# A change to a kernel

A Trainium2 kernel in Tile for eight cores. Each change is traced through the code before it is run; then its result is given, and at the end why.

## The inputs

From the reference program:

~~~python
D_MODEL = 1024
BATCH = 1
SEQ = 1024
DEPTH = 2
N_MIXERS = 2
A_HEADS = 8
A_HEAD_DIM = 128
A_WIDTH = A_HEADS * A_HEAD_DIM
A_KV_LATENT = 256
IDX_HEADS = 8
IDX_DIM = 64
TOPK_MAX = 256
Q_BLOCK = 128
A_IN_COLS = A_WIDTH + A_KV_LATENT + IDX_HEADS * IDX_DIM + IDX_DIM + IDX_HEADS + A_WIDTH
B_HEADS = 4
B_WIDTH = 2 * D_MODEL
B_V_DIM = B_WIDTH // B_HEADS
B_QK_DIM = B_V_DIM // 2
B_QK_COLS = 2 * B_HEADS * B_QK_DIM
CONV_WIDTH = 4
CHUNK = 64
B_IN_COLS = B_QK_COLS + B_WIDTH + 2 * B_HEADS + B_WIDTH + B_WIDTH
N_A_LAYERS = (DEPTH + 1) // 2
N_B_LAYERS = DEPTH // 2
DEEPNORM_ALPHA = (2 * DEPTH) ** 0.25
DEEPNORM_BETA = (8 * DEPTH) ** -0.25
NORM_EPS = 1e-5
kernel_name = "dsa_mlstm_interleaved_deepnorm"
_drawn_inputs = setup_float32
def setup_float32(seed: int = 0) -> dict:
    key = jax.random.key(0)
    ks = jax.random.split(key, 20)
    f32 = jnp.float32
    def nrm(k, shape, scale):
        return jax.random.normal(k, shape, f32) * scale
    nA, nB = N_A_LAYERS, N_B_LAYERS
    return {
        "x": nrm(ks[0], (BATCH, SEQ, D_MODEL), 1.0),
        "a_w_in": nrm(ks[1], (nA, D_MODEL, A_IN_COLS), D_MODEL ** -0.5),
        "a_kv_norm_g": 1.0 + nrm(ks[2], (nA, A_KV_LATENT), 0.02),
        "a_w_uk": nrm(ks[3], (nA, A_HEADS, A_HEAD_DIM, A_KV_LATENT), A_KV_LATENT ** -0.5),
        "a_w_uv": nrm(ks[4], (nA, A_HEADS, A_KV_LATENT, A_HEAD_DIM), A_KV_LATENT ** -0.5),
        "a_w_out": nrm(ks[5], (nA, A_WIDTH, D_MODEL), A_WIDTH ** -0.5 * DEEPNORM_BETA),
        "a_ln_g": 1.0 + nrm(ks[6], (nA, D_MODEL), 0.02),
        "a_ln_b": nrm(ks[7], (nA, D_MODEL), 0.02),
        "b_w_in": nrm(ks[8], (nB, D_MODEL, B_IN_COLS), D_MODEL ** -0.5),
        "b_i_bias": nrm(ks[9], (nB, B_HEADS), 0.1),
        "b_f_bias": jnp.linspace(3.0, 6.0, B_HEADS, dtype=f32)[None, :] + nrm(ks[10], (nB, B_HEADS), 0.1),
        "b_conv_w": nrm(ks[11], (nB, CONV_WIDTH, B_QK_COLS), CONV_WIDTH ** -0.5),
        "b_conv_b": nrm(ks[12], (nB, B_QK_COLS), 0.02),
        "b_head_norm_g": 1.0 + nrm(ks[13], (nB, B_HEADS, B_V_DIM), 0.02),
        "b_w_out": nrm(ks[14], (nB, B_WIDTH, D_MODEL), B_WIDTH ** -0.5 * DEEPNORM_BETA),
        "b_ln_g": 1.0 + nrm(ks[15], (nB, D_MODEL), 0.02),
        "b_ln_b": nrm(ks[16], (nB, D_MODEL), 0.02),
    }
def setup_float32(seed=0):
    import zlib
    import numpy as np
    out = dict(_drawn_inputs(seed))
    spreads = {}
    factors = {'a_kv_norm_g': 8.0,
     'a_ln_g': 2.698,
     'b_i_bias': 200.0,
     'b_conv_b': 47.271,
     'b_head_norm_g': 85.546,
     'b_ln_g': 23.449,
     'b_ln_b': 23.425,
     'a_ln_b': 3.792}
    for name, (base, spread) in spreads.items():
        noise = np.random.default_rng([zlib.crc32(name.encode()), seed]).standard_normal(out[name].shape)
        drawn = base * np.exp(spread * noise) if base else spread * noise
        out[name] = __import__('jax').numpy.asarray(drawn.astype(out[name].dtype))
    for name, factor in factors.items():
        out[name] = (out[name] * factor).astype(out[name].dtype)
    return out
def setup_inputs():
    return {k: jnp.asarray(v).astype(jnp.bfloat16) for k, v in setup_float32(0).items()}
~~~

## The kernel

This version passes the check below. Parts that the changes do not touch are left out, as marked.

~~~python
import numpy as np
import concourse.bass as bass
import concourse.tile as tile
from concourse import mybir
from concourse.libnrt import PhysicalAddress, get_dma_mask_from_physical, logical_to_physical_core_id
BF = mybir.dt.bfloat16
F32 = mybir.dt.float32
ACT = mybir.ActivationFunctionType
ALU = mybir.AluOpType
AX = mybir.AxisListType
CORES = ("core_a", "core_b", "hbm")
GROUPS = [list(range(8))]
NR = 13
BIG = float(2**22)
ALPHA = float(4**0.25)
EPS = 1e-5
V0, I0, F0, O0, Z0 = 2048, 4096, 4100, 4104, 6152
def input_shard_spec():
    return {
        "x": (None, CORES, None),
    }
def core_of_chip(arm, rank, engines):
    logical = arm.logical - arm.logical % 8 + rank
    phys = logical_to_physical_core_id(logical, arm.node_id_4, trn_type="TRN2")
    pa = PhysicalAddress.from_phys(phys, node_id=arm.node_id_4)
    mask = get_dma_mask_from_physical(arm.pa.phys, phys)
    some, left = 0, engines
    for b in range(16):
        if left and mask >> b & 1:
            some |= 1 << b
            left -= 1
    return dict(pid=pa.pnc, routing_id=pa.rid, dma_engine_mask=some)
def kernel(tc, ins, outs):
    nc = tc.nc
    V, S, P, T = nc.vector, nc.scalar, nc.gpsimd, nc.tensor
    out = outs[0]
    pid = nc.sync.partition_id()
    tok = nc.inline_tensor(np.arange(1024, dtype=np.float32).reshape(1024, 1), name="tokidx")
    pick = np.zeros((8, 4, 128), np.float32)
    for r in range(8):
        pick[r, r // 2] = 1.0
    pick = nc.inline_tensor(pick.reshape(32, 128), name="pick")
# ... lines 43 to 47 left out
    ):
        def ps1(shape, dt=F32):
            return pp.tile(shape, dt, name="ps1", tag="ps1", bufs=4)
        def ps2(shape, dt=F32):
            return pp.tile(shape, dt, name="ps2", tag="ps2", bufs=2)
        def rsqrt(dst, src, scale, shape, eps=EPS):
            tmp = kp.tile(shape, F32, name="rsq_t", tag="rsq_t")
            a = V.tensor_scalar(tmp[:], src, scale, eps, ALU.mult, ALU.add)
            return a, P.tensor_tensor(dst, tmp[:], mhalf[:, 0 : shape[1]], ALU.pow)
        def after(load, trig):
            tc.add_manual_dep(load.ins, trig.ins.name,
                              mybir.DependencyInfo(mybir.DependencyClass.Sync, mybir.DependencyReason.DATA),
                              reason="keeps the queues free for the exchange")
        def behind(inst, first):
            tc.add_manual_dep(inst.ins, first.ins.name,
                              mybir.DependencyInfo(mybir.DependencyClass.NoSync, mybir.DependencyReason.DATA),
                              reason="issue order")
        x_bf = sp.tile([128, 1024], BF, name="x_bf")
        nc.sync.dma_start(x_bf[:], ins["x"][0])
        awin = ins["a_w_in"][0].rearrange("(k p) n -> p k n", p=128)
        bwin = ins["b_w_in"][0].rearrange("(k p) n -> p k n", p=128)
        w_k = wp.tile([128, 8, 128], BF, name="w_k")
        nc.scalar.dma_start(w_k[:, :, 0:64], awin[:, :, 1792:1856])
        w_ix = wp.tile([128, 8, 648], BF, name="w_ix")
# ... lines 72 to 74 left out
        w_c = wp.tile([128, 8, 256], BF, name="w_c")
        nc.scalar.dma_start(w_c[:], awin[:, :, 1024:1280])
        tcol = sp.tile([128, 1], F32, name="tcol")
        nc.sync.dma_start(tcol[:], tok[bass.ds(pid * 128, 128), :])
        kvg = sp.tile([128, 256], BF, name="kvg")
        nc.sync.dma_start(kvg[:], ins["a_kv_norm_g"][0].partition_broadcast(128))
        hd = pid // 2
        idf = sp.tile([128, 128], F32, name="idf")
        P.memset(idf[:], 0.0)
        P.affine_select(out=idf[:], in_=idf[:], compare_op=ALU.not_equal, fill=1.0, base=0,
                        pattern=[[-1, 128]], channel_multiplier=1)
        idb = sp.tile([128, 128], BF, name="idb")
        V.tensor_copy(idb[:], idf[:])
        third = sp.tile([128, NR], F32, name="third")
        for r in range(NR):
            P.memset(third[:, r : r + 1], float(3.0 ** -(r + 1)))
        thirds = sp.tile([128, 2], F32, name="thirds")
        P.memset(thirds[:, 0:1], 1.0 / 3)
        P.memset(thirds[:, 1:2], 2.0 / 3)
        most = sp.tile([128, 2], F32, name="most")
        P.memset(most[:, 0:1], 1024.0 - 256)
        P.memset(most[:, 1:2], 1024.0 - 2 * 256)
        mhalf = sp.tile([128, 8], F32, name="mhalf")
        P.memset(mhalf[:], -0.5)
        def keep_warm(n, first=None):
            pwm = ps1([128, 512])
            for i in range(n):
                mm = T.matmul(pwm[:], warm[:, 0:128], warm[:], start=True, stop=True)
                if first and i == 0:
                    after(mm, first)
        warm = sp.tile([128, 512], BF, name="warm")
        V.memset(warm[:], 0.0)
        pe_first = []
        def pe_order(mm):
            if pe_first:
                behind(mm, pe_first[-1])
            pe_first.append(mm)
        pwm = ps2([128, 1024])
        def spin(n):
            for i in range(n):
                pe_order(T.matmul(pwm[:, 0:512], warm[:, 0:128], warm[:], start=True, stop=True))
        spin(9)
        xT = sp.tile([128, 8, 128], BF, name="xT")
        pt = ps1([128, 8, 128], BF)
        for k in range(8):
            pe_order(T.transpose(pt[:, k, :], x_bf[:, k * 128 : (k + 1) * 128], idb[:]))
        V.tensor_copy(xT[:], pt[:])
        spin(2)
        ksend = sp.tile([128, 256], BF, name="ksend")
        kall = sp.tile([128, 8, 256], BF, name="kall")
        pk = ps1([128, 128])
        for k in range(8):
            pe_order(T.matmul(pk[:], w_k[:, k, :], xT[:, k, :], start=k == 0, stop=k == 7))
        V.tensor_copy(ksend[:, 0:128], pk[:])
        k_split = V.tensor_tensor(ksend[:, 128:256], pk[:], ksend[:, 0:128], ALU.subtract)
        with tc.collective(replica_groups=GROUPS, shared_outs=[kall[:]], sems=1, stream="k") as cc:
            inc = cc.remote_dma_broadcast_einops(kall[:], ksend[:], remote_sem=cc.sems[0],
                                                 repeat="R p f -> S p R f")
            cc.wait_inc(cc.sems[0], inc, acquire=[kall[:]])
        k_trig = cc.last_trigger
        w_uk = wp.tile([128, 8, 256], BF, name="w_uk")
        after(nc.sync.dma_start(w_uk[:], ins["a_w_uk"][0].rearrange("h d c -> d h c")), k_trig)
        w_uv = wp.tile([128, 8, 2, 128], BF, name="w_uv")
        for d, e in ((0, 6), (2, 0)):
            m = 2 if d == 0 else 6
            after(nc.sync.dma_start(w_uv[:, d : d + m], ins["a_w_uv"][0, e : e + m].rearrange("h (a p) d -> p h a d", p=128)), k_trig)
        w_q = wp.tile([128, 8, 1024], BF, name="w_q")
        after(nc.sync.dma_start(w_q[:], awin[:, :, 0:1024]), k_trig)
        for h in range(6, 8):
            P.tensor_scalar(w_uk[:, h, :], w_uk[:, h, :], float(2.0 ** (h + 1)), None, ALU.mult)
        iot = kp.tile([128, 1024], F32, name="iot", tag="rl")
        P.iota(iot[:], pattern=[[1, 1024]], base=0, channel_multiplier=0,
               allow_small_or_imprecise_dtypes=True)
        dist = kp.tile([128, 1024], F32, name="dist", tag="L")
        step = sp.tile([128, NR, 2], F32, name="step")
        for i in range(2):
            P.tensor_scalar(step[:, :, i], third[:], -2.0 * (1 + i) / 3, None, ALU.mult)
        P.memset(step[:, NR - 1, 0:1], -(3.0 ** -NR))
        P.memset(step[:, NR - 1, 1:2], 0.0)
        behind(V.tensor_scalar(dist[:], iot[:], tcol[:], None, ALU.subtract), k_split)
        cmask = sp.tile([128, 1024], F32, name="cmask")
        V.tensor_scalar(cmask[:], dist[:], 0.0, -1e30, ALU.is_gt, ALU.mult)
        dneg = sp.tile([128, 1024], F32, name="dneg")
        V.tensor_scalar(dneg[:], dist[:], float(128**0.5), BIG, ALU.mult, ALU.subtract)
        qs = sp.tile([128, 8, 128], BF, name="qs")
        qt = kp.tile([128, 2, 2, 128], BF, name="qt", tag="PT")
        qe = qs[:].rearrange("p (h o) t -> p o h t", o=2)
        def head_cols(dst, c):
            for k in range(8):
                pe_order(T.matmul(dst, w_ix[:, k, c : c + 128], xT[:, k, :], start=k == 0, stop=k == 7))
        for g in range(2):
            pa = ps1([128, 2, 128])
            pb = ps1([128, 4, 128])
            for i in range(2):
                head_cols(pa[:, i, :], 64 + (2 * g + i) * 128)
# ... lines 170 to 172 left out
            V.tensor_copy(qe[0:64, 0, s_], pa[0:64])
            S.copy(qt[64:128, g], pb[64:128, 0:2])
            V.tensor_tensor(qe[64:128, 0, s_], pb[64:128, 0:2], qt[64:128, g], ALU.subtract)
            S.copy(qt[0:64, g], pb[0:64, 1:3])
            V.tensor_tensor(qe[0:64, 1, s_], pb[0:64, 1:3], qt[0:64, g], ALU.subtract)
            S.copy(qe[64:128, 1, s_], pa[64:128])
            if g == 0:
                pw = ps1([128, 8])
                for k in range(8):
                    pe_order(T.matmul(pw[:], xT[:, k, :], w_ix[:, k, 640:648], start=k == 0, stop=k == 7))
                wi = sp.tile([128, 8], F32, name="wi")
                V.tensor_copy(wi[:], pw[:])
        pc = ps1([128, 256])
        for k in range(8):
            pe_order(T.matmul(pc[:], xT[:, k, :], w_c[:, k, :], start=k == 0, stop=k == 7))
        csq = kp.tile([128, 256], F32, name="csq", tag="hsq")
        cssq = sp.tile([128, 1], F32, name="cssq")
        S.activation(csq[:], pc[:], ACT.Square, accum_out=cssq[:])
        crs = sp.tile([128, 1], F32, name="crs")
        rsqrt(crs[:], cssq[:], 1.0 / 256, [128, 1])
        csend = sp.tile([128, 512], BF, name="csend")
        call = sp.tile([128, 8, 256], BF, name="call", tag="call")
        V.scalar_tensor_tensor(csend[:, 0:256], pc[:], crs[:], kvg[:], ALU.mult, ALU.mult)
        def load_oz(dst, c, trig=None):
            ld = nc.sync.dma_start(dst[:, :, 0:256], bwin[:, :, O0 + c * 256 : O0 + c * 256 + 256])
            ld2 = nc.sync.dma_start(dst[:, :, 256:512], bwin[:, :, Z0 + c * 256 : Z0 + c * 256 + 256])
            if trig:
                after(ld, trig)
                after(ld2, trig)
        sc = sp.tile([128, 1024], F32, name="sc")
        for h in range(8):
            px = ps2([128, 1024])
            for n in range(2):
                for j in range(2):
                    pe_order(T.matmul(px[:, n * 512 : (n + 1) * 512], qs[:, h, :],
                                      kall[:, n * 4 : n * 4 + 4, j * 128 : j * 128 + 128], start=j == 0, stop=j == 1))
            if h == 0:
                sc2 = sp.tile([128, 1024], F32, name="sc2", tag="zs")
            rl = kp.tile([128, 1024], F32, name="rl", tag="rl")
            S.activation(rl[:], px[:], ACT.Relu)
            if h == 1:
                V.tensor_scalar(sc2[:], rl[:], wi[:, 1:2], None, ALU.mult)
            else:
                acc = sc2 if h % 2 else sc
                V.scalar_tensor_tensor(acc[:], rl[:], wi[:, h : h + 1], acc[:] if h else cmask[:], ALU.mult, ALU.add)
            if h == 2:
                pt = ps1([128, 2, 128], BF)
                for a in range(2):
                    pe_order(T.transpose(pt[:, a, :], csend[:, a * 128 : (a + 1) * 128], idb[:]))
                V.tensor_copy(csend[:, 256:512], pt[:])
                with tc.collective(replica_groups=GROUPS, shared_outs=[call[:]], sems=1, stream="c") as cc:
                    inc = cc.remote_dma_broadcast_einops(call[:], csend[:, 256:512], remote_sem=cc.sems[0],
                                                         repeat="R p f -> S p R f")
                    cc.wait_inc(cc.sems[0], inc, acquire=[call[:]])
                c_trig = cc.last_trigger
                def late(dst, src):
                    after(nc.sync.dma_start(dst, src), c_trig)
        vsend = sp.tile([128, 2, 512], BF, name="vsend", tag="x1s")
        vall = [wp.tile([128, 8, 512], BF, name="vall0", tag="w_ix"), sp.tile([128, 8, 512], BF, name="vall1", tag="qkT")]
        for g in range(2):
            pv = ps1([128, 512])
            for a in range(2):
                pe_order(T.matmul(pv[:], csend[:, 256 + a * 128 : 384 + a * 128], w_uv[:, g * 4 : g * 4 + 4, a, :], start=a == 0, stop=a == 1))
            S.copy(vsend[:, g], pv[:])
            with tc.collective(replica_groups=GROUPS, shared_outs=[vall[g][:]], sems=1, stream="v%d" % g) as cc:
                inc = cc.remote_dma_broadcast_einops(vall[g][:], vsend[:, g], remote_sem=cc.sems[0],
                                                     repeat="R p f -> S p R f")
                cc.wait_inc(cc.sems[0], inc, acquire=[vall[g][:]])
        w_z = wp.tile([128, 8, 1024], BF, name="w_z")
        late(w_z[:], awin[:, :, 1864:2888])
        w_ao = wp.tile([128, 8, 1024], BF, name="w_ao")
        late(w_ao[:], ins["a_w_out"][0].rearrange("(k p) n -> p k n", p=128))
        alg = sp.tile([128, 1024], BF, name="alg")
        late(alg[:], ins["a_ln_g"][0].partition_broadcast(128))
        alb = sp.tile([128, 1024], BF, name="alb")
        late(alb[:], ins["a_ln_b"][0].partition_broadcast(128))
        w_g = wp.tile([128, 8, 68], BF, name="w_g")
        P.memset(w_g[:], 0.0)
        late(w_g[:, :, 0:4], bwin[:, :, I0 : I0 + 4])
        late(w_g[:, :, 64:68], bwin[:, :, F0 : F0 + 4])
        qko = hd * 256 + (pid % 2) * 1024
        w_qk = wp.tile([128, 8, 256], BF, name="w_qk")
        late(w_qk[:], bwin[:, :, bass.ds(qko, 256)])
        cw = sp.tile([128, 2, 4], BF, name="cw")
        cb = sp.tile([128, 2], BF, name="cb")
        for b in range(2):
            late(cw[:, b, :], ins["b_conv_w"][0, :, bass.ds(qko + b * 128, 128)].rearrange("j p -> p j"))
            late(cb[:, b : b + 1], ins["b_conv_b"][0, bass.ds(qko + b * 128, 128)].rearrange("(p o) -> p o", o=1))
        gb = sp.tile([68, 1], BF, name="gb")
        P.memset(gb[:], 0.0)
        late(gb[0:4], ins["b_i_bias"][0].rearrange("(p o) -> p o", o=1))
        late(gb[64:68], ins["b_f_bias"][0].rearrange("(p o) -> p o", o=1))
        mine = sp.tile([4, 128], F32, name="mine")
        late(mine[:], pick[bass.ds(pid * 4, 4), :])
        w_v = wp.tile([128, 8, 256], BF, name="w_v", tag="w_c")
        late(w_v[:], bwin[:, :, bass.ds(pid * 256 + V0, 256)])
        hng = sp.tile([128, 2048], BF, name="hng")
        late(hng[:], ins["b_head_norm_g"][0].rearrange("h v -> (h v)").partition_broadcast(128))
        w_oz = {}
        qh = sp.tile([128, 8, 128], BF, name="qh")
        qlat = sp.tile([128, 2, 8, 128], BF, name="qlat")
        zc = kp.tile([128, 1024], F32, name="zc", tag="L")
        tz = kp.tile([128, 1024], F32, name="tz", tag="L")
        zs = sp.tile([128, 1024], F32, name="zs", tag="zs")
        Sall = [None, None]
        act_line = []
        def act_order(op):
            if act_line:
                behind(op, act_line[-1])
            act_line.append(op)
        cols = [slice(0, 512), slice(512, 1024)]
        psq, psz, pss = [None], [None, None], {}
        def pe_q():
            psq[0] = ps2([128, 8, 128])
            for h in range(8):
                for k in range(8):
                    pe_order(T.matmul(psq[0][:, h, :], w_q[:, k, h * 128 : (h + 1) * 128], xT[:, k, :], start=k == 0, stop=k == 7))
        def ev_q(n):
            act_order(S.copy(qh[:, n * 4 : n * 4 + 4], psq[0][:, n * 4 : n * 4 + 4]))
        psl = [None, None]
        def pe_lat(a):
            psl[a] = ps2([128, 8, 128])
            for h in range(8):
                pe_order(T.matmul(psl[a][:, h, :], w_uk[:, h, a * 128 : (a + 1) * 128], qh[:, h, :], start=True, stop=True))
        def ev_lat(a):
            act_order(S.copy(qlat[:, a], psl[a][:]))
        def pe_z(n):
            psz[n] = ps1([128, 512])
            for k in range(8):
                pe_order(T.matmul(psz[n][:], xT[:, k, :], w_z[:, k, cols[n]], start=k == 0, stop=k == 7))
        def ev_tz(n):
            act_order(S.activation(tz[:, cols[n]], psz[n][:], ACT.Tanh, scale=0.5))
        def ev_zc(n):
            act_order(S.activation(zc[:, cols[n]], psz[n][:], ACT.Copy, scale=0.5))
        z_ops = []
        for i in range(8):
            for b, op in ((0, ALU.mult), (1, ALU.add)):
                z_ops.append((slice(i * 128, i * 128 + 128), b, op))
        def z_piece():
            c, b, op = z_ops.pop(0)
            return P.tensor_tensor(zs[:, c], zs[:, c] if b else tz[:, c], zc[:, c], op)
        def pe_s(h):
            pss[h] = ps2([128, 1024])
            for n in range(2):
                for a in range(2):
                    pe_order(T.matmul(pss[h][:, n * 512 : (n + 1) * 512], qlat[:, a, h, :],
                                      call[:, n * 4 : n * 4 + 4, a * 128 : a * 128 + 128], start=a == 0, stop=a == 1))
            Sv[h] = pss[h][:]
        def ev_s(h):
            if h % 4 == 0:
                Sall[h // 4] = wp.tile([128, 4, 1024], F32, name="Sall%d" % (h // 4), tag=("w_q", "w_z")[h // 4])
            act_order(S.activation(Sall[h // 4][:, h % 4, :], pss[h][:], ACT.Copy, scale=float(2.0 ** (h + 1))))
            Sv[h] = Sall[h // 4][:, h % 4, :]
        plan = {
            0: [(ev_q, 0)],
            1: [(ev_q, 1), (pe_lat, 0), (pe_lat, 1)],
            2: [(ev_lat, 0), (pe_z, 0)],
            3: [(ev_lat, 1), (pe_s, 0), (pe_z, 1), (pe_s, 1)],
            5: [(ev_tz, 0)],
            6: [(ev_s, 0), (pe_s, 2)],
            7: [(ev_zc, 0)],
            8: [(ev_tz, 1)],
            9: [(ev_s, 1), (pe_s, 3)],
            10: [(ev_zc, 1)],
            11: [(ev_s, 2), (pe_s, 4)],
            12: [(ev_s, 3), (pe_s, 5)],
        }
        Sv = {}
        smax = sp.tile([128, 1], F32, name="smax")
        lo = sp.tile([128, 1], F32, name="lo")
        eq0 = sp.tile([128, 256], F32, name="eq0", tag="eq")
        junk = sp.tile([128, 1024], BF, name="junk")
        junk2 = sp.tile([128, 1024], BF, name="junk2")
        V.tensor_tensor_reduce(sc[:], sc2[:], sc[:], 1.0, -3e38, ALU.add, ALU.max, smax[:])
        V.tensor_scalar(eq0[:], sc[:, 0:256], -1e29, None, ALU.max, ALU.min, accum_out=lo[:])
        pe_q()
        rng = sp.tile([128, 1], F32, name="rng")
        V.tensor_tensor(rng[:], smax[:], lo[:], ALU.subtract)
        tn = kp.tile([128, 2], F32, name="tn", tag="tn")
        V.scalar_tensor_tensor(tn[:], thirds[:], rng[:], lo[:].to_broadcast([128, 2]), ALU.mult, ALU.add)
        wn = sp.tile([128, NR], F32, name="wn")
        P.tensor_scalar(wn[:], third[:], rng[:], None, ALU.mult)
        steps = sp.tile([128, NR, 2], F32, name="steps")
        P.tensor_scalar(steps[:], step[:], rng[:], None, ALU.mult)
        for r in range(NR):
            cc2 = kp.tile([128, 2], F32, name="cc2", tag="cc2")
            act_order(S.activation(junk2[:], sc[:], ACT.Sign, bias=tn[:, 1:2], scale=-1.0, accum_out=cc2[:, 1:2]))
            for f, arg in plan.get(r, []):
                f(arg)
            count = V.tensor_scalar(junk[:], sc[:], tn[:, 0:1], None, ALU.is_lt, ALU.add, accum_out=cc2[:, 0:1])
            bn = kp.tile([128, 2], F32, name="bn", tag="bn")
            base = V.tensor_tensor(bn[:], tn[:] if r < NR - 1 else tn[:, 0:1].to_broadcast([128, 2]), steps[:, r, :], ALU.add)
            behind(base, count)
            for i in range({8: 2, 9: 3, 10: 3, 11: 3}.get(r, 0)):
                z_piece()
            g2 = kp.tile([128, 2], F32, name="g2", tag="g2")
            kk = kp.tile([128, 1], F32, name="kk", tag="kk")
            behind(V.scalar_tensor_tensor(g2[:], cc2[:], 0.0, most[:], ALU.add, ALU.is_le, accum_out=kk[:]), base)
            tn = kp.tile([128, 2], F32, name="tn", tag="tn")
            V.scalar_tensor_tensor(tn[:], kk[:].to_broadcast([128, 2]), wn[:, r : r + 1], bn[:], ALU.mult, ALU.add)
        lo, hi = tn[:, 0:1], tn[:, 1:2]
        ge = kp.tile([128, 1024], F32, name="rl", tag="rl")
        nhi = sp.tile([128, 1], F32, name="nhi")
        V.tensor_scalar(ge[:], sc[:], hi, None, ALU.is_ge)
        need = sp.tile([128, 1], F32, name="need")
        geb = sp.tile([128, 1024], F32, name="geb", tag="geb")
        act_order(S.activation(geb[:], ge[:], ACT.Copy, scale=BIG))
        ev_s(4)
        pe_s(6)
        act_order(S.activation(junk2[:], ge[:], ACT.Copy, accum_out=nhi[:]))
        ev_s(5)
        pe_s(7)
        eq = sp.tile([128, 1024], F32, name="eq")
        V.scalar_tensor_tensor(eq[:], sc[:], lo, ge[:], ALU.is_ge, ALU.subtract)
        sel0 = P.tensor_tensor(dneg[:], geb[:], dneg[:], ALU.add)
        while z_ops:
            behind(z_piece(), sel0)
        cum = kp.tile([128, 1024], F32, name="rl", tag="rl")
        V.tensor_scalar(need[:], nhi[:], -1.0, 256.0, ALU.mult, ALU.add)
        sel = V.tensor_tensor_scan(cum[:], eq[:], cmask[:], 0.0, ALU.add, ALU.max)
        V.scalar_tensor_tensor(eq[:], cum[:], need[:], eq[:], ALU.is_le, ALU.mult)
        sel_end = V.scalar_tensor_tensor(dneg[:], eq[:], BIG, dneg[:], ALU.mult, ALU.add)
        ga = sp.tile([128, 1024], BF, name="ga")
        def att_p(h):
            L = kp.tile([128, 1024], F32, name="L", tag="L")
            nm = kp.tile([128, 1], F32, name="nm", tag="nm")
            V.tensor_tensor_reduce(L[:], Sv[h], dneg[:], -float(2.0 ** -(h + 1) * 128**-0.5), 3e38, ALU.add, ALU.min, nm[:])
            Pb = kp.tile([128, 1024], BF, name="Pb", tag="Pb")
            sm = kp.tile([128, 1], F32, name="sm", tag="sm", bufs=4)
            S.activation(Pb[:], L[:], ACT.Exp, bias=nm[:], scale=-1.0, accum_out=sm[:])
            return Pb, sm
        def att_t(i, Pb):
            pt = ps1([128, 8, 128], BF)
            for b in range(8):
                T.transpose(pt[:, b, :], Pb[:, b * 128 : (b + 1) * 128], idb[:])
            PT = kp.tile([128, 8, 128], BF, name="PT", tag="PT")
            if i % 2 == 0:
                V.tensor_copy(PT[:], pt[:])
            else:
                S.copy(PT[:], pt[:])
            return PT
        def att_o(i, PT, sm):
            h = order[i]
            po = ps1([128, 128])
            for b in range(8):
                T.matmul(po[:], PT[:, b, :], vall[i // 4][:, b, i % 4 * 128 : i % 4 * 128 + 128], start=b == 0, stop=b == 7)
            rs = kp.tile([128, 1], F32, name="rs", tag="rs")
            V.reciprocal(rs[:], sm[:])
            V.scalar_tensor_tensor(ga[:, h * 128 : (h + 1) * 128], po[:], rs[:], zs[:, h * 128 : (h + 1) * 128], ALU.mult, ALU.mult)
        gT = sp.tile([128, 8, 128], BF, name="gT")
        py = [None]
        def att_y(i, h):
            pt = ps1([128, 128], BF)
            T.transpose(pt[:], ga[:, h * 128 : (h + 1) * 128], idb[:])
            if i % 2:
                V.tensor_copy(gT[:, h, :], pt[:])
            else:
                S.copy(gT[:, h, :], pt[:])
            if i == 0:
                py[:] = [ps2([128, 1024])[:, 0:512] for n in range(2)]
            for n in range(2):
                T.matmul(py[n], gT[:, h, :], w_ao[:, h, n * 512 : (n + 1) * 512], start=i == 0, stop=i == 7)
        st = {}
        order = [6, 7, 0, 1, 2, 3, 4, 5]
# ... lines 437 to 445 left out
        w_oz4 = wp.tile([128, 8, 512], BF, name="w_oz4", tag="w_ix")
# ... lines 447 to 449 left out
        for g in range(2):
            w4 = wp.tile([128, 2, 8, 512], BF, name="w_ozs%d" % g, tag=("w_q", "w_z")[g])
            w_ozs.append(w4)
            for j in range(2):
                w_oz[g * 2 + j] = w4[:, j]
                load_oz(w4[:, j], g * 2 + j)
        def layer_stats(res, base, pys, pre, rg, g):
            cs = [slice(0, 512), slice(512, 1024)]
            sm = sp.tile([128, 2], F32, name=pre + "sum")
            ms = sp.tile([128, 4], F32, name=pre + "means")
            vs = sp.tile([128, 2], F32, name=pre + "var")
            sq = kp.tile([128, 1024], F32, name="rl", tag="rl")
            a0 = V.scalar_tensor_tensor(res[:, cs[0]], base[:, cs[0]], ALPHA, pys[0], ALU.mult, ALU.add, accum_out=sm[:, 0:1])
            a1 = V.tensor_scalar(ms[:, 0:1], sm[:, 0:1], -1.0 / (512 * 32), None, ALU.mult)
            S.activation(sq[:, cs[0]], res[:, cs[0]], ACT.Square, bias=ms[:, 0:1], scale=1.0 / 32, accum_out=vs[:, 0:1])
# ... lines 465 to 471 left out
            v1_ = sp.tile([128, 1], F32, name=pre + "v")
            vv = V.tensor_scalar(v1_[:], vs[:, 0:1], vs[:, 1:2], ms[:, 3:4], ALU.add, ALU.subtract)
            behind(vv, r0)
            rstd = sp.tile([128, 1], F32, name=pre + "rstd")
# ... lines 476 to 480 left out
        res = sp.tile([128, 1024], F32, name="res")
        rg = sp.tile([128, 1024], F32, name="rg")
        rstd = layer_stats(res, x_bf, py, "a", rg, alg)
        x1b = sp.tile([128, 1024], BF, name="x1b", tag="ga")
        x1s = sp.tile([128, 8, 128], BF, name="x1s", tag="x1s")
        xa = wp.tile([128, 2, 8, 4, 128], BF, name="xa", tag="w_ao")
        for j in range(2):
# ... lines 488 to 493 left out
            with tc.collective(replica_groups=GROUPS, shared_outs=[xa[:, j]], sems=1, stream="x%d" % j) as cc:
                inc = cc.remote_dma_broadcast_einops(xa[:, j].rearrange("p r k t -> p r (k t)"),
                                                     x1s[:, j * 4 : j * 4 + 4, :].rearrange("p k t -> p (k t)"),
                                                     remote_sem=cc.sems[0], repeat="R p f -> S p R f")
                cc.wait_inc(cc.sems[0], inc, acquire=[xa[:, j]])
        def xat(k, tb, n=1):
            if n == 1:
                return xa[:, k // 4, tb, k % 4, :]
            return xa[:, k // 4, tb : tb + n, k % 4, :]
        gsend = sp.tile([128, 128], BF, name="gsend")
        P.memset(gsend[:], 0.0)
        gall = sp.tile([128, 8, 128], BF, name="gall", tag="call")
# ... lines 506 to 508 left out
        gbf = sp.tile([68, 1], F32, name="gbf")
        behind(V.tensor_copy(gbf[0:4], gb[0:4]), sel_end)
        behind(V.tensor_scalar(gbf[64:68], gb[64:68], -1.0, None, ALU.mult), sel_end)
        gl = sp.tile([68, 128], F32, name="gl")
# ... lines 513 to 517 left out
        with tc.collective(replica_groups=GROUPS, shared_outs=[gall[:]], sems=1, stream="g") as cc:
            inc = cc.remote_dma_broadcast_einops(gall[:], gsend[:], remote_sem=cc.sems[0],
                                                 repeat="R p f -> S p R f")
            cc.wait_inc(cc.sems[0], inc, acquire=[gall[:]])
        g_trig = cc.last_trigger
        x1 = sp.tile([128, 1024], F32, name="x1", tag="res")
        V.scalar_tensor_tensor(x1[:], rg[:], rstd[:], alb[:], ALU.mult, ALU.add)
        blg = sp.tile([128, 1024], BF, name="blg", tag="alg")
        after(nc.sync.dma_start(blg[:], ins["b_ln_g"][0].partition_broadcast(128)), g_trig)
        blb = sp.tile([128, 1024], BF, name="blb", tag="alb")
        after(nc.sync.dma_start(blb[:], ins["b_ln_b"][0].partition_broadcast(128)), g_trig)
        bwo = ins["b_w_out"][0].rearrange("(k p) n -> p k n", p=128)
        G = [sp.tile([128, 4, 256], F32, name="G%d" % i, tag=("geb", "dneg")[i]) for i in range(2)]
        def gate_mm(c, px, ks):
            return [T.matmul(px[:], x1s[:, k, :], w_oz[c][:, k, :], start=k == 0, stop=k == 7) for k in ks]
        def out_gate(c, first=None, px=None):
# ... lines 534 to 538 left out
            th = kp.tile([128, 512], F32, name="thoz", tag="thoz")
            S.activation(th[:], px[:], ACT.Tanh, scale=0.5)
            g1 = kp.tile([128, 256], F32, name="g1", tag="g1")
# ... lines 542 to 550 left out
        zero = sp.tile([128, 1], F32, name="zero")
        P.memset(zero[:], 0.0)
        mineb = sp.tile([128, 2, 128], BF, name="mineb")
# ... lines 554 to 556 left out
        nB = sp.tile([128, 1024], F32, name="nB", tag="cmask")
        arow = sp.tile([128, 1024], F32, name="arow", tag="sc")
        Mb = sp.tile([128, 1024], F32, name="Mb", tag="rg")
        c8 = sp.tile([8, 3, 128], F32, name="c8")
        acol = sp.tile([128, 8], F32, name="acol")
        floor = sp.tile([128, 8], F32, name="floor")
        Md = wp.tile([128, 8, 128], F32, name="Md", tag="w_uv")
        def gate_pick(g):
            out_ = []
            for n in range(2):
                pg = ps1([128, 512])
                pe_chain(T.matmul(pg[:], mineb[:, g, :], gall[:, n * 4 : n * 4 + 4, :], start=True, stop=True))
                out_.append(pg)
            return out_
        def gate_rows(pf):
            for n in range(2):
                c = slice(n * 512, n * 512 + 512)
                chain(V.tensor_tensor_scan(nB[:, c], pf[n][:], zero[:].to_broadcast([128, 512]),
                                           nB[:, 511:512] if n else 0.0, ALU.add, ALU.add))
        def gate_i(pi, first):
            for n in range(2):
                behind(S.copy(arow[:, n * 512 : n * 512 + 512], pi[n][:]), first)
        def gate_a():
            for n in range(2):
                c = slice(n * 512, n * 512 + 512)
                P.tensor_tensor(arow[:, c], arow[:, c], nB[:, c], ALU.add)
        def to_col(i, row):
            nc.sync.dma_start(c8[:, i, :], row[0:1, :].rearrange("o (a t) -> o a t", a=8))
        def gate_cols():
            pcl = ps1([128, 8])
            T.matmul(pcl[:], c8[:, 0, :], idf[0:8, 0:8], start=True, stop=True)
            V.tensor_copy(acol[:], pcl[:])
        def floor_cols():
            pcl = ps1([128, 8])
            pe_s_order(T.matmul(pcl[:], c8[:, 1, :], idf[0:8, 0:8], start=True, stop=True))
            S.activation(floor[:], pcl[:], ACT.Exp)
        line = []
        def chain(inst):
            if line:
                behind(inst, line[-1])
            line.append(inst)
        dm = sp.tile([128, 128], F32, name="dm")
        P.memset(dm[:], 0.0)
        P.affine_select(out=dm[:], in_=dm[:], compare_op=ALU.is_ge, fill=1e30, base=0,
                        pattern=[[1, 128]], channel_multiplier=-1)
        cwf = sp.tile([128, 2, 4], F32, name="cwf")
        behind(V.tensor_copy(cwf[:], cw[:]), sel_end)
        cbf = sp.tile([128, 2], F32, name="cbf")
        behind(V.tensor_copy(cbf[:], cb[:]), sel_end)
        qk1 = sp.tile([128, 2, 1024], BF, name="qk1", tag="qlat")
        qkT = sp.tile([128, 4, 1024], BF, name="qkT", tag="qkT")
        pqk = [ps2([128, 1024]) for b in range(2)]
        pe_line = []
        def pe_chain(mm):
            if pe_line:
                behind(mm, pe_line[-1])
            pe_line.append(mm)
        def project(b, j):
            for n in range(2):
                for k in range(j * 4, j * 4 + 4):
                    pe_chain(T.matmul(pqk[b][:, n * 512 : (n + 1) * 512], w_qk[:, k, b * 128 : (b + 1) * 128],
                                      xat(k, n * 4, 4), start=k == 0, stop=k == 7))
# ... lines 619 to 625 left out
        for b in range(2):
            us.append(kp.tile([128, 1024], F32, name="L", tag="L"))
# ... lines 628 to 630 left out
        def conv_taps(b, taps):
            for j in taps:
                d = 3 - j
                chain(V.scalar_tensor_tensor(us[b][:, d:], pqk[b][:, : 1024 - d], cwf[:, b, j : j + 1], us[b][:, d:], ALU.mult, ALU.add))
        def conv_out(b):
            with tc.collective(replica_groups=GROUPS, shared_outs=[qkT[:, b], qkT[:, b + 2]], sems=1, stream="q%d" % b) as cc:
                for arm in tc.SwitchCoreId([mybir.EngineType.Pool]):
                    r = arm.logical % 8
                    for peer in (r ^ 1, r):
                        cc.remote_dma(qkT[:, r % 2 * 2 + b, :], qk1[:, b, :], remote_sem=cc.sems[0], **core_of_chip(arm, peer, 16))
                cc.wait_inc(cc.sems[0], 32, acquire=[qkT[:, b], qkT[:, b + 2]])
        ths = [kp.tile([128, 1024], F32, name="rl", tag="rl") for b in range(2)]
        conv_taps(0, (0, 1, 2))
# ... lines 644 to 653 left out
        def run_max(a, b):
            chain(V.tensor_tensor_scan(Mb[:, a:b], arow[:, a:b], arow[:, a:b], Mb[:, a - 1 : a] if a else 0.0, ALU.max, ALU.max))
# ... lines 656 to 666 left out
        v1 = sp.tile([128, 8, 257], BF, name="v1", tag="kall")
# ... lines 668 to 676 left out
        w_bo = [wp.tile([128, 8, 1024], BF, name="w_bo0", tag="w_q")[:],
                w_ozs[1][:].rearrange("p j k n -> p (j k n)").rearrange("p (k n) -> p k n", k=8)]
        w_xa = xa[:].rearrange("p a r k t -> p a (r k t)").rearrange("p a (k n) -> p a k n", k=8)
        w_oz7 = sp.tile([128, 8, 512], BF, name="w_oz7", tag="call")
# ... lines 681 to 683 left out
        hs = wp.tile([128, 8, 258], BF, name="hs", tag="w_uk")
        hr = sp.tile([128, 8, 258], BF, name="hr", tag="qlat")
        hq = sp.tile([128, 8], F32, name="hq")
        rda = sp.tile([128, 8], F32, name="rda")
        s_line = []
        def pe_s_order(mm):
            if s_line:
                behind(mm, s_line[-1])
            s_line.append(mm)
        def value(tb):
# ... lines 694 to 696 left out
            rd = kp.tile([128, 2], F32, name="rd", tag="rd")
# ... lines 698 to 701 left out
            sq = kp.tile([128, 256], F32, name="hsq", tag="hsq")
# ... lines 703 to 709 left out
        def decay(sb):
            t0 = sb * 128
            E = kp.tile([128, 1024], F32, name="E", tag=("L", "rl")[sb % 2])
            if sb < 7:
                S.activation(E[:, t0 + 128 :], Mb[:, t0 + 128 :], ACT.Exp, bias=acol[:, sb : sb + 1], scale=-1.0)
            S.activation(E[:, t0 : t0 + 128], Md[:, sb, :], ACT.Exp, bias=acol[:, sb : sb + 1], scale=-1.0)
            Es.append(E)
# ... lines 717 to 719 left out
        def og2_part(i):
            for mm in gate_mm(2, pog, range(4 * i, 4 * i + 4)):
                pe_s_order(mm)
        og2_part(0)
        for sb in range(8):
# ... lines 725 to 732 left out
            pT = sp.tile([128, 1024 - t0], BF, name="pT%d" % sb, tag=("junk", "junk2", "qs", "xT", "qh", "ksend", "ga", "gT")[sb])
# ... lines 734 to 754 left out
        with tc.collective(replica_groups=GROUPS, shared_outs=[hr[:]], sems=1, stream="h") as cc:
            inc = cc.remote_dma_broadcast_einops(hr[:], hs[:], remote_sem=cc.sems[0],
                                                 rearrange="R p S f -> S p R f")
            cc.wait_inc(cc.sems[0], inc, acquire=[hr[:]])
        out_gate(3)
        after(nc.sync.dma_start(w_bo[1][:, 4:8], bwo[:, 12:16]), cc.last_trigger)
        out_gate(4)
        ssq = sp.tile([128, 4], F32, name="ssq")
        V.tensor_reduce(ssq[:], hr[:, :, 256:258].rearrange("p (h j) o -> p h j o", j=2), AX.XY, ALU.add)
        hrs = sp.tile([128, 4], F32, name="hrs")
        hss = sp.tile([128, 4], F32, name="hss")
# ... lines 766 to 770 left out
        hn = sp.tile([128, 4, 512], BF, name="hn", tag="zs")
        hT = sp.tile([128, 16, 128], BF, name="hT", tag="sc")
        py = [ps2([128, 1024])[:, 0:512] for n in range(2)]
# ... lines 774 to 794 left out
        res2 = sp.tile([128, 1024], F32, name="res2", tag="eq")
        rg2 = sp.tile([128, 1024], F32, name="rg2", tag="rg")
        rstd = layer_stats(res2, x1, py, "b", rg2, blg)
        ob = sp.tile([128, 1024], BF, name="ob", tag="x_bf")
        pairs = [(1,), (2, 3), (4, 5), (6, 7)]
        for j in range(2):
# ... lines 801 to 803 left out
            with tc.collective(replica_groups=GROUPS, shared_outs=[oall[:, j]], sems=4, stream="o%d" % j) as cc:
                for arm in tc.SwitchCoreId([mybir.EngineType.Pool]):
# ... lines 806 to 808 left out
                    else:
                        cc.wait_entry_barrier(synchronizes=[oall[:, j]])
                        for i in range(4):
                            cc.wait_inc(cc.sems[i], 8 * len(pairs[i]), acquire=[oall[:, j, pairs[i][0] : pairs[i][-1] + 1, :]])
        for j in range(2):
            c = slice(j * 512, j * 512 + 512)
# ... lines 815 to 819 left out
~~~

## The check

Each version is built for the chip and then run in the instruction-level simulator with its race detector on. The run must end, and the outputs must be finite and agree with the reference within bounds. A version can fail by a data race, a semaphore race, a deadlock, NaN or inf, wrong values, a read of memory that it has not written, or a refusal by the build. The simulator fills memory that was never written with NaN and refuses most reads of bytes that still belong to an earlier tile. Tile gives a tile its slot at its first write; tiles of one tag take their slots in the order in which the code first writes them, while other ready work may be reordered; a deadlock over slots is found when the kernel is built.

## Change 1, to the kernel above

~~~diff
--- before.py
+++ after.py
@@ -182,17 +182,6 @@
                     pe_order(T.matmul(pw[:], xT[:, k, :], w_ix[:, k, 640:648], start=k == 0, stop=k == 7))
                 wi = sp.tile([128, 8], F32, name="wi")
                 V.tensor_copy(wi[:], pw[:])
-        pc = ps1([128, 256])
-        for k in range(8):
-            pe_order(T.matmul(pc[:], xT[:, k, :], w_c[:, k, :], start=k == 0, stop=k == 7))
-        csq = kp.tile([128, 256], F32, name="csq", tag="hsq")
-        cssq = sp.tile([128, 1], F32, name="cssq")
-        S.activation(csq[:], pc[:], ACT.Square, accum_out=cssq[:])
-        crs = sp.tile([128, 1], F32, name="crs")
-        rsqrt(crs[:], cssq[:], 1.0 / 256, [128, 1])
-        csend = sp.tile([128, 512], BF, name="csend")
-        call = sp.tile([128, 8, 256], BF, name="call", tag="call")
-        V.scalar_tensor_tensor(csend[:, 0:256], pc[:], crs[:], kvg[:], ALU.mult, ALU.mult)
         def load_oz(dst, c, trig=None):
             ld = nc.sync.dma_start(dst[:, :, 0:256], bwin[:, :, O0 + c * 256 : O0 + c * 256 + 256])
             ld2 = nc.sync.dma_start(dst[:, :, 256:512], bwin[:, :, Z0 + c * 256 : Z0 + c * 256 + 256])
@@ -206,68 +195,57 @@
                 for j in range(2):
                     pe_order(T.matmul(px[:, n * 512 : (n + 1) * 512], qs[:, h, :],
                                       kall[:, n * 4 : n * 4 + 4, j * 128 : j * 128 + 128], start=j == 0, stop=j == 1))
-            if h == 0:
-                sc2 = sp.tile([128, 1024], F32, name="sc2", tag="zs")
-            rl = kp.tile([128, 1024], F32, name="rl", tag="rl")
+            rl = kp.tile([128, 1024], F32, name="rl", tag="L" if h in (0, 2) else "rl")
             S.activation(rl[:], px[:], ACT.Relu)
             if h == 1:
+                sc2 = sp.tile([128, 1024], F32, name="sc2", tag="zs")
                 V.tensor_scalar(sc2[:], rl[:], wi[:, 1:2], None, ALU.mult)
             else:
-                acc = sc2 if h % 2 else sc
-                V.scalar_tensor_tensor(acc[:], rl[:], wi[:, h : h + 1], acc[:] if h else cmask[:], ALU.mult, ALU.add)
-            if h == 2:
-                pt = ps1([128, 2, 128], BF)
-                for a in range(2):
-                    pe_order(T.transpose(pt[:, a, :], csend[:, a * 128 : (a + 1) * 128], idb[:]))
-                V.tensor_copy(csend[:, 256:512], pt[:])
-                with tc.collective(replica_groups=GROUPS, shared_outs=[call[:]], sems=1, stream="c") as cc:
-                    inc = cc.remote_dma_broadcast_einops(call[:], csend[:, 256:512], remote_sem=cc.sems[0],
-                                                         repeat="R p f -> S p R f")
-                    cc.wait_inc(cc.sems[0], inc, acquire=[call[:]])
-                c_trig = cc.last_trigger
-                def late(dst, src):
-                    after(nc.sync.dma_start(dst, src), c_trig)
+                acc = sc if h in (0, 2, 5, 7) else sc2
+                (P if h in (0, 2) else V).scalar_tensor_tensor(acc[:], rl[:], wi[:, h : h + 1], acc[:] if h else cmask[:], ALU.mult, ALU.add)
+        pc = ps1([128, 256])
+        for k in range(8):
+            pe_order(T.matmul(pc[:], xT[:, k, :], w_c[:, k, :], start=k == 0, stop=k == 7))
+        csq = kp.tile([128, 256], F32, name="csq", tag="hsq")
+        cssq = sp.tile([128, 1], F32, name="cssq")
+        S.activation(csq[:], pc[:], ACT.Square, accum_out=cssq[:])
+        crs = sp.tile([128, 1], F32, name="crs")
+        P.tensor_scalar(crs[:], cssq[:], 1.0 / 256, EPS, ALU.mult, ALU.add)
+        P.tensor_tensor(crs[:], crs[:], mhalf[:, 0:1], ALU.pow)
+        csend = sp.tile([128, 512], BF, name="csend")
+        call = sp.tile([128, 8, 256], BF, name="call", tag="call")
+        cn = kp.tile([128, 256], F32, name="cn", tag="hsq")
+        c_scaled = S.activation(cn[:], pc[:], ACT.Copy, scale=crs[:])
+        P.tensor_tensor(csend[:, 0:256], cn[:], kvg[:], ALU.mult)
+        w_z = wp.tile([128, 8, 1024], BF, name="w_z")
+        after(nc.sync.dma_start(w_z[:], awin[:, :, 1864:2888]), k_trig)
+        pct, pvs = [], []
+        def pe_ct():
+            pct.append(ps1([128, 2, 128], BF))
+            for a in range(2):
+                pe_order(T.transpose(pct[0][:, a, :], csend[:, a * 128 : (a + 1) * 128], idb[:]))
+        c_trig = [None]
+        def ev_ct():
+            act_order(S.copy(csend[:, 256:512], pct[0][:]))
+            with tc.collective(replica_groups=GROUPS, shared_outs=[call[:]], sems=1, stream="c") as cc:
+                inc = cc.remote_dma_broadcast_einops(call[:], csend[:, 256:512], remote_sem=cc.sems[0],
+                                                     repeat="R p f -> S p R f")
+                cc.wait_inc(cc.sems[0], inc, acquire=[call[:]])
+            c_trig[0] = cc.last_trigger
         vsend = sp.tile([128, 2, 512], BF, name="vsend", tag="x1s")
         vall = [wp.tile([128, 8, 512], BF, name="vall0", tag="w_ix"), sp.tile([128, 8, 512], BF, name="vall1", tag="qkT")]
-        for g in range(2):
-            pv = ps1([128, 512])
-            for a in range(2):
-                pe_order(T.matmul(pv[:], csend[:, 256 + a * 128 : 384 + a * 128], w_uv[:, g * 4 : g * 4 + 4, a, :], start=a == 0, stop=a == 1))
-            S.copy(vsend[:, g], pv[:])
+        def pe_v():
+            for g in range(2):
+                pv = ps1([128, 512])
+                for a in range(2):
+                    pe_order(T.matmul(pv[:], csend[:, 256 + a * 128 : 384 + a * 128], w_uv[:, g * 4 : g * 4 + 4, a, :], start=a == 0, stop=a == 1))
+                pvs.append(pv)
+        def ev_v(g):
+            act_order(S.copy(vsend[:, g], pvs[g][:]))
             with tc.collective(replica_groups=GROUPS, shared_outs=[vall[g][:]], sems=1, stream="v%d" % g) as cc:
                 inc = cc.remote_dma_broadcast_einops(vall[g][:], vsend[:, g], remote_sem=cc.sems[0],
                                                      repeat="R p f -> S p R f")
                 cc.wait_inc(cc.sems[0], inc, acquire=[vall[g][:]])
-        w_z = wp.tile([128, 8, 1024], BF, name="w_z")
-        late(w_z[:], awin[:, :, 1864:2888])
-        w_ao = wp.tile([128, 8, 1024], BF, name="w_ao")
-        late(w_ao[:], ins["a_w_out"][0].rearrange("(k p) n -> p k n", p=128))
-        alg = sp.tile([128, 1024], BF, name="alg")
-        late(alg[:], ins["a_ln_g"][0].partition_broadcast(128))
-        alb = sp.tile([128, 1024], BF, name="alb")
-        late(alb[:], ins["a_ln_b"][0].partition_broadcast(128))
-        w_g = wp.tile([128, 8, 68], BF, name="w_g")
-        P.memset(w_g[:], 0.0)
-        late(w_g[:, :, 0:4], bwin[:, :, I0 : I0 + 4])
-        late(w_g[:, :, 64:68], bwin[:, :, F0 : F0 + 4])
-        qko = hd * 256 + (pid % 2) * 1024
-        w_qk = wp.tile([128, 8, 256], BF, name="w_qk")
-        late(w_qk[:], bwin[:, :, bass.ds(qko, 256)])
-        cw = sp.tile([128, 2, 4], BF, name="cw")
-        cb = sp.tile([128, 2], BF, name="cb")
-        for b in range(2):
-            late(cw[:, b, :], ins["b_conv_w"][0, :, bass.ds(qko + b * 128, 128)].rearrange("j p -> p j"))
-            late(cb[:, b : b + 1], ins["b_conv_b"][0, bass.ds(qko + b * 128, 128)].rearrange("(p o) -> p o", o=1))
-        gb = sp.tile([68, 1], BF, name="gb")
-        P.memset(gb[:], 0.0)
-        late(gb[0:4], ins["b_i_bias"][0].rearrange("(p o) -> p o", o=1))
-        late(gb[64:68], ins["b_f_bias"][0].rearrange("(p o) -> p o", o=1))
-        mine = sp.tile([4, 128], F32, name="mine")
-        late(mine[:], pick[bass.ds(pid * 4, 4), :])
-        w_v = wp.tile([128, 8, 256], BF, name="w_v", tag="w_c")
-        late(w_v[:], bwin[:, :, bass.ds(pid * 256 + V0, 256)])
-        hng = sp.tile([128, 2048], BF, name="hng")
-        late(hng[:], ins["b_head_norm_g"][0].rearrange("h v -> (h v)").partition_broadcast(128))
         w_oz = {}
         qh = sp.tile([128, 8, 128], BF, name="qh")
         qlat = sp.tile([128, 2, 8, 128], BF, name="qlat")
@@ -285,6 +263,8 @@
         def pe_q():
             psq[0] = ps2([128, 8, 128])
             for h in range(8):
+                if h == 6:
+                    pe_ct()
                 for k in range(8):
                     pe_order(T.matmul(psq[0][:, h, :], w_q[:, k, h * 128 : (h + 1) * 128], xT[:, k, :], start=k == 0, stop=k == 7))
         def ev_q(n):
@@ -323,11 +303,43 @@
                 Sall[h // 4] = wp.tile([128, 4, 1024], F32, name="Sall%d" % (h // 4), tag=("w_q", "w_z")[h // 4])
             act_order(S.activation(Sall[h // 4][:, h % 4, :], pss[h][:], ACT.Copy, scale=float(2.0 ** (h + 1))))
             Sv[h] = Sall[h // 4][:, h % 4, :]
+        w_ao = wp.tile([128, 8, 1024], BF, name="w_ao")
+        alg = sp.tile([128, 1024], BF, name="alg")
+        alb = sp.tile([128, 1024], BF, name="alb")
+        w_g = wp.tile([128, 8, 68], BF, name="w_g")
+        P.memset(w_g[:], 0.0)
+        qko = hd * 256 + (pid % 2) * 1024
+        w_qk = wp.tile([128, 8, 256], BF, name="w_qk")
+        cw = sp.tile([128, 2, 4], BF, name="cw")
+        cb = sp.tile([128, 2], BF, name="cb")
+        gb = sp.tile([68, 1], BF, name="gb")
+        P.memset(gb[:], 0.0)
+        mine = sp.tile([4, 128], F32, name="mine")
+        w_v = wp.tile([128, 8, 256], BF, name="w_v", tag="w_c")
+        hng = sp.tile([128, 2048], BF, name="hng")
+        def late(dst, src):
+            after(nc.sync.dma_start(dst, src), c_trig[0])
+        def late_all():
+            late(w_ao[:], ins["a_w_out"][0].rearrange("(k p) n -> p k n", p=128))
+            late(alg[:], ins["a_ln_g"][0].partition_broadcast(128))
+            late(alb[:], ins["a_ln_b"][0].partition_broadcast(128))
+            late(w_g[:, :, 0:4], bwin[:, :, I0 : I0 + 4])
+            late(w_g[:, :, 64:68], bwin[:, :, F0 : F0 + 4])
+            late(w_qk[:], bwin[:, :, bass.ds(qko, 256)])
+            for b in range(2):
+                late(cw[:, b, :], ins["b_conv_w"][0, :, bass.ds(qko + b * 128, 128)].rearrange("j p -> p j"))
+                late(cb[:, b : b + 1], ins["b_conv_b"][0, bass.ds(qko + b * 128, 128)].rearrange("(p o) -> p o", o=1))
+            late(gb[0:4], ins["b_i_bias"][0].rearrange("(p o) -> p o", o=1))
+            late(gb[64:68], ins["b_f_bias"][0].rearrange("(p o) -> p o", o=1))
+            late(mine[:], pick[bass.ds(pid * 4, 4), :])
+            late(w_v[:], bwin[:, :, bass.ds(pid * 256 + V0, 256)])
+            late(hng[:], ins["b_head_norm_g"][0].rearrange("h v -> (h v)").partition_broadcast(128))
         plan = {
-            0: [(ev_q, 0)],
-            1: [(ev_q, 1), (pe_lat, 0), (pe_lat, 1)],
-            2: [(ev_lat, 0), (pe_z, 0)],
-            3: [(ev_lat, 1), (pe_s, 0), (pe_z, 1), (pe_s, 1)],
+            0: [(ev_q, 0), (ev_ct, None), (ev_q, 1), (pe_lat, 0), (pe_lat, 1), (pe_v, None)],
+            1: [(ev_lat, 0), (pe_z, 0)],
+            2: [(ev_lat, 1), (pe_s, 0)],
+            3: [(ev_v, 0), (pe_z, 1), (pe_s, 1)],
+            4: [(ev_v, 1), (late_all, None)],
             5: [(ev_tz, 0)],
             6: [(ev_s, 0), (pe_s, 2)],
             7: [(ev_zc, 0)],
@@ -358,7 +370,7 @@
             cc2 = kp.tile([128, 2], F32, name="cc2", tag="cc2")
             act_order(S.activation(junk2[:], sc[:], ACT.Sign, bias=tn[:, 1:2], scale=-1.0, accum_out=cc2[:, 1:2]))
             for f, arg in plan.get(r, []):
-                f(arg)
+                f() if arg is None else f(arg)
             count = V.tensor_scalar(junk[:], sc[:], tn[:, 0:1], None, ALU.is_lt, ALU.add, accum_out=cc2[:, 0:1])
             bn = kp.tile([128, 2], F32, name="bn", tag="bn")
             base = V.tensor_tensor(bn[:], tn[:] if r < NR - 1 else tn[:, 0:1].to_broadcast([128, 2]), steps[:, r, :], ALU.add)
~~~

### Trace

**Step 1. The diff in order.**
- Hunk 1 removes the early `pc`/`csq`/`cssq`/`crs`/`csend`/`call` block.
- Hunk 2a, head loop: `rl` takes kp tag "L" for h 0 and 2, else "rl". `sc2` (tag "zs") is created at h = 1. Accumulators become `sc` for h 0, 2, 5, 7 and `sc2` for 1, 3, 4, 6. Heads 0 and 2 run on `P`.
- Hunk 2b: the `pc` block follows the heads, with the power on `P` in place in `crs`, a new `cn` (tag "hsq") scaled on ScalarE, and the product with `kvg` on `P`. `w_z` loads after `k_trig`.
- Hunk 2c: the transpose, collective "c", the value matmuls and collectives "v0"/"v1" become `pe_ct`, `ev_ct`, `pe_v`, `ev_v`. `c_trig` becomes a list.
- Hunk 3: `pe_q` calls `pe_ct()` at h = 6.
- Hunk 4: the late tiles are declared after `ev_s`, their loads sit in `late_all`, and `plan` is rewritten for rounds 0 to 4.
- Hunk 5: `f() if arg is None else f(arg)`.

**Step 2. Does every head enter the score exactly once?**
- h = 0: `acc[:] if h else cmask[:]` gives sc = rl·wi0 + cmask; this is the first write of `sc`.
- h = 1: `V.tensor_scalar(sc2[:], rl[:], wi[:, 1:2], ...)` first writes `sc2`.
- h = 2 adds to sc, 3 and 4 to sc2, 5 to sc, 6 to sc2, 7 to sc.
- `V.tensor_tensor_reduce(sc[:], sc2[:], sc[:], ...)` joins them. All eight heads are in, and only fp32 summation order differs. The -1e30 of `cmask` enters once, as before.

**Step 3. Are the operands on GpSimd legal?** The `P.scalar_tensor_tensor` reads `rl`, `wi`, `cmask` or `sc`, all SBUF: PSUM is read by the ScalarE Relu. `cn` exists so that `pc` is read only by ScalarE, and `P.tensor_tensor(csend[:, 0:256], cn[:], kvg[:], ALU.mult)` touches SBUF only. This matters because the Trainium skill's PSUM page says GpSimd cannot touch PSUM. The Trainium skill does not say whether GpSimd takes the scalar-tensor-tensor form; a pointer scalar on `P` already appears in `P.tensor_scalar(wn[:], third[:], rng[:], ...)`. Some risk stays here.

**Step 4. Scaling on ScalarE.** `S.activation(cn[:], pc[:], ACT.Copy, scale=crs[:])` has a [128,1] per-partition scale, which the ScalarE page of the Trainium skill allows. `crs` is written by `P.tensor_scalar` and then rewritten by the `pow`; both touch the same tile, so the read is ordered after the second. The result pc·crs·kvg is rounded to BF once at `csend`, as in the old fused instruction: no value change beyond fp32 rounding.

**Step 5. Slots of tags "L", "rl", "hsq", "zs".**
- "L" first writes: `dist`, rl0, rl2, then `tz` (round 5), `zc` (round 7). `dist` is last read by `cmask` and `dneg`, neither of which needs a score. With two slots, rl2 takes the slot of `dist`, `tz` that of rl0, and `zc` that of rl2; each previous reader is upstream.
- "rl": `iot`, rl1, rl3 to rl7, later `ge`. Each is read by one accumulate.
- "hsq": `csq` has no reader; `cn` needs only `crs`, which follows `csq`. One slot would be enough.
- "zs": `sc2` is last read by the reduce before round 0, and `zs` is written from round 8 by `z_piece`.
No cycle arises, and no tag gets a larger tile.

**Step 6. PSUM tag ps1, four one-bank slots.** First writes from the moved block: `pc`, `pct`, `pv0`, `pv1`, `psz[0]`, `psz[1]`.
- The first four can hold all four slots once `pa`, `pb`, `pw` are evacuated.
- `psz[0]` (round 1) needs the slot of `pc`, freed by Square and `c_scaled`.
- `psz[1]` (round 3) needs that of `pct`, freed by `S.copy(csend[:, 256:512], pct[0][:])` in round 0.
Could the next first write need a slot that waits on itself? `pv0` and `pv1` are freed by `ev_v` in rounds 3 and 4, and nothing before those asks for a seventh slot.

**Step 7. PSUM tag ps2, two slots.** Order: px6, px7, psq, psl0, psl1, pss0, pss1, pss2.
- psq follows px6, psl0 px7, psl1 psq (freed by both `ev_q` in round 0).
- pss0 (round 2) follows psl0, freed by `ev_lat 0` in round 1. pss1 (round 3) follows psl1, freed by `ev_lat 1` in round 2.
- pss2 (round 6) follows `ev_s 0` of that round, and the rest is unchanged.

**Step 8. Do the forced orders of PE and ScalarE cross?**
PE: pc, q heads 0–5, the `pct` transposes, q heads 6–7, lat0, lat1, v0, v1, z0, s0, z1, s1.
ScalarE: Sign0, ev_q0, ev_ct, ev_q1, Sign1, ev_lat0, Sign2, ev_lat1, Sign3, ev_v0, Sign4, ev_v1.
- ev_q0 needs heads 0–3, ahead of the transposes; ev_ct needs only the transposes; ev_q1 needs heads 4–7.
- `c_scaled` is outside `act_order`, but ev_ct depends on it through `csend` and `pct`, while it needs no Sign or q result. An order exists.
- lat needs `qh` from both ev_q. v needs `csend[:, 256:512]`. s0 needs `qlat` from both ev_lat and `call`. `call` needs only ev_ct of every core, and no core's ev_ct waits on `call`.
The transposes inside `pe_q` write another bank between two complete head groups, so they clear no open group.

**Step 9. Collectives and their buffers.** "c" is created in round 0, v0 in round 3, v1 in round 4, in the same order on all cores. Each keeps its own `cc.sems[0]`, `inc` and acquire. `vall[0]` shares "w_ix": the readers of `w_ix` (`head_cols`, `pw`) precede the score matmuls in PE order. `shared_outs` still names every destination. `call` is first read by `pe_s(0)` in round 2, traced after `ev_ct`; `vall` is first read in `att_o`.

**Step 10. Late names.** `late_all` runs in round 4, after `c_trig[0]` is set in round 0. All fourteen old destinations were compared: `w_z` moves to `k_trig`, and the other thirteen appear in `late_all` or its bias and convolution pairs. `w_z` is loaded before `pe_z(0)` in round 1. `w_v` reuses "w_c" after the `pc` matmuls. `w_g` and `gb` keep their memsets before the partial DMAs. `w_ao`, `alg`, `gb`, `cw` are first read after the rounds. Some left-out lines could name `c_trig` directly; nothing printed does.

**Step 11. Closures.** `ev_ct` uses `act_order`, defined later but before the first call; `pe_ct` runs when `pe_q()` is called, after `csend`. Every `None` argument meets a function without parameters, and argument 0 still reaches `f(0)`.

**Step 12. Weighing.** No printed line gives a race, an unwritten read, a slot cycle or a missing head. The riskiest new access is the `call` read moved to round 2, closed by `cc.wait_inc(cc.sems[0], inc, acquire=[call[:]])` traced in round 0. The main residual doubt is the builder's view of `P.scalar_tensor_tensor`. The forecast is that the version should pass.

Verdict before the run: it passes the check (chance of passing: 80 in 100).

### Result

The version was refused by the build.

~~~text
ValueError: I-333: Engine Pool is invalid for TensorScalarPtr instruction. Must be DVE. A scalar_tensor_tensor runs only on the Vector engine (DVE), and the compiler refuses the program. Use nc.vector.scalar_tensor_tensor
~~~

## Trying a fix

The message says that the Pool engine cannot run `scalar_tensor_tensor`, there called TensorScalarPtr. One printed line asks for it: `(P if h in (0, 2) else V).scalar_tensor_tensor(acc[:], rl[:], wi[:, h : h + 1], ...)`, which picks Pool for heads 0 and 2. Before the change heads 0 and 2 used `V` there. Steps 3 and 12 held this as a doubt but still forecast a pass; the pointer scalar of `P.tensor_scalar(wn[:], ...)` shows only that another form runs on Pool. A repair must keep both heads on Pool and compute rl·wi plus `cmask` or `sc`. The passing kernel already uses `P.tensor_scalar` with a pointer scalar and `P.tensor_tensor` with an add, so those two replace the fused form. Moving the heads to `V` would undo the aim. No other printed line calls the fused form on `P`.

~~~diff
--- before.py
+++ after.py
@@ -203,5 +203,9 @@
             else:
                 acc = sc if h in (0, 2, 5, 7) else sc2
-                (P if h in (0, 2) else V).scalar_tensor_tensor(acc[:], rl[:], wi[:, h : h + 1], acc[:] if h else cmask[:], ALU.mult, ALU.add)
+                if h in (0, 2):
+                    P.tensor_scalar(rl[:], rl[:], wi[:, h : h + 1], None, ALU.mult)
+                    P.tensor_tensor(acc[:], rl[:], acc[:] if h else cmask[:], ALU.add)
+                else:
+                    V.scalar_tensor_tensor(acc[:], rl[:], wi[:, h : h + 1], acc[:], ALU.mult, ALU.add)
         pc = ps1([128, 256])
         for k in range(8):
~~~

Both Pool forms already occur in the passing kernel, so this refusal should go. The product overwrites `rl` in place, which needs no new tile or slot, and its only reader is the following add. The `V` branch never meets h = 0, so it needs no `cmask`. The refusal may have hidden a later fault: a left-out line that passes `c_trig` as a trigger would now meet a list, and the moved collectives have not yet been run. Passing remains likely. Chance of passing: 79 in 100.

The patched version passed the check.

The run confirms that the refusal is gone and that the hunk, tested alone, is enough to pass; the patched version was not run on a chip. The patch cures the fault for the check. Heads 0 and 2 stay on Pool, and what is given up is the fused form there: each now takes two Pool instructions. The forecast's remark on left-out lines that use `c_trig` was a guess, and no such fault showed.

## Why change 1 failed

The deciding rule comes from the message: this instruction form "Must be DVE", whatever the memory its operands lie in. Shapes, slots and order play no part. Before the change every printed `scalar_tensor_tensor` was called on `V`, the score's accumulate included, and that protected these lines. The message does not say which of the two heads it met; head 0 is likely, being traced first.

On a chip. The build refuses this version, so no program exists and nothing reaches a chip.

The trace in hindsight. Step 3 went wrong. It met the exact line, left open whether GpSimd takes the form, and then leaned on `P.tensor_scalar(wn[:], third[:], rng[:], ...)`. That is another instruction: one tensor and a pointer scalar, without a second tensor. The step checked memory legality (no PSUM) and left instruction legality open, and step 12 still forecast a pass.

The unchanged code held a hint. Its printed scalar_tensor_tensor calls are all on `V`, while Pool carries `tensor_tensor`, `tensor_scalar`, `memset`, `iota` and `affine_select`. That is a hint only; the rule itself stands in the message.

Step 5 says of tag "rl" that each tile "is read by one accumulate". That holds for rl3 to rl7, but `iot` is read by the subtraction that makes `dist`, rl1 by the multiply that first writes `sc2`, and `ge` by three instructions. Its conclusion on the slots is unaffected. The run of the patched version brought out no second fault.

To carry over. When a change moves an instruction to `nc.gpsimd`, check that this very instruction form is allowed there; a legal `tensor_scalar` or `tensor_tensor` on Pool does not vouch for `scalar_tensor_tensor`, which the build accepts only on `nc.vector`.
